# A change to a kernel

A Trainium2 kernel in Tile. Each change is traced through the code before it is run; then its result is given, and at the end why.

## The reference

~~~python
import numpy as np
def setup_inputs():
    m, k, n = 4096, 4096, 4096
    return {
        "a": np.random.randn(m, k).astype(np.float32),
        "b": np.random.randn(k, n).astype(np.float32),
    }
def reference(a: np.ndarray, b: np.ndarray) -> np.ndarray:
    x = np.matmul(a, b)
    return 0.5 * x * (1 + np.tanh(np.sqrt(2 / np.pi) * (x + 0.044715 * x**3)))
import ml_dtypes as _ml_dtypes
import numpy as _np
_setup_inputs, _reference = setup_inputs, reference
def setup_inputs():
    def given(v):
        return v.astype(_np.float32) if getattr(v, "dtype", None) == _np.float64 else v
    return {name: given(v) for name, v in _setup_inputs().items()}
def reference(**inputs):
    out = _reference(**inputs)
    one = not isinstance(out, (tuple, list))
    got = [_np.asarray(v).astype(t) for v, t in zip([out] if one else out, ['float32'])]
    return got[0] if one else tuple(got)
import numpy as _np_drawn
_drawn = setup_inputs
def setup_inputs():
    _np_drawn.random.seed(234168313)
    return _drawn()
~~~

## The kernel

This version passes the check below. Parts that the changes do not touch are left out, as marked.

~~~python
from contextlib import ExitStack
import concourse.bass as bass
import concourse.tile as tile
from concourse import mybir
from concourse._compat import with_exitstack
F32 = mybir.dt.float32
F16 = mybir.dt.float16
BF16 = mybir.dt.bfloat16
U32 = mybir.dt.uint32
I32 = mybir.dt.int32
ACT = mybir.ActivationFunctionType
ALU = mybir.AluOpType
# ... lines 13 to 22 left out
QPH = 4
# ... lines 24 to 36 left out
QUARTER_A = {"1": "11", "2": "12", "4": "22"}
QUARTER_B = {"1": "11", "2": "21", "3": "22"}
MADE = ("5", "6", "7", "4")
RAW = {"P1": "11", "P2": "21", "P3": "22"}
NAMES = ("P1", "P2", "P3", "P4", "P5", "P6", "P7")
BUSY = {"PE": 20.2, "DVE": 15.3, "ACT": 20.4, "POOL": 12.2, "SP": 5.0}
UNDER_WAY = {"POOL": [(0.68, 12.2)] * 4}
LAG = 0.2
MARGIN = 0.6
LANES = 8
BEGIN = 3.0
SPREAD = 1.0
MOVE = {
    "store": 1.365, "fetch": 1.45, "quarter": 1.65, "piece": 1.3, "out": 0.74, "raw_a": 1.32, "raw_b": 0.655,
    "raw_a0": 1.384, "raw_b0": 0.65, "tiny": 0.2, "out_half": 0.3,
}
WEIGHT = {
    "raw_a0": 1.31, "raw_b0": 1.06, "store": 1.71, "fetch": 2.42, "quarter": 2.16, "piece": 2.16, "raw_a": 1.11,
    "raw_b": 1.06, "out": 1.05,
}
COST = {
    "full": 0.861, "double": 1.722, "half": 0.876, "wide": 0.983,
    "sum": 1.19, "sums": 2.28, "sum/2": 0.66, "turn": 1.26, "add": 0.68, "add16": 0.69, "small": 0.35, "stat": 2.2,
    "copy": 0.59, "gelu": 0.63, "zero": 0.33, "wide_copy": 2.0, "part": 0.42, "square": 1.06, "weigh": 0.76, "weigh0": 0.5,
    "POOL": 0.56, "SP": 0.4,
}
EVERY = {
    "sum": 1.14, "sums": 2.2, "sum/2": 0.62, "add": 0.605, "add16": 0.62, "copy": 0.49, "gelu": 0.54, "square": 0.955, "weigh": 0.75, "weigh0": 0.4,
    "part": 0.34, "turn": 1.2,
}
def modes_of(**kw):
    return {name: mode for mode, names in kw.items() for name in names.split()}
CHOICE = {}
EARLIER = {}
N_RAW = 4
RAW_MAKES = {}
RAW_CUT = {1: "P3", 2: "P7 P3", 3: "P3"}
GROUPS = {
    4: modes_of(m="P1 P2 P3 P4 P5 P6 P7"),
    5: modes_of(m="P1 P2 P3 P4 P5 P6 P7"),
    6: modes_of(m="P1 P2 P3 P4 P5 P6 P7"),
    7: modes_of(m="P1 P2 P3 P4 P5 P6 P7"),
    8: modes_of(m="P1 P2 P3 P4 P5 P6 P7"),
    9: modes_of(m="P1 P2 P3 P4 P5 P6 P7"),
    10: modes_of(m="P1 P2 P3 P4 P5 P6 P7"),
    11: modes_of(m="P1 P2 P3 P4 P5 P6 P7"),
    12: modes_of(m="P1 P2 P3 P4 P5 P6 P7"),
    13: modes_of(m="P1 P2 P3 P4 P5 P6 P7"),
    14: modes_of(m="P1 P2 P3 P4 P5 P6 P7"),
    15: modes_of(m="P1 P2 P3 P4 P5 P6 P7"),
}
# ... lines 88 to 93 stand in the diff
WEIGH_TO = 14
TURN3 = 30.0
TEMPS = ()
SLACK = 40.0
TURN_PLAN = (("11", "11", "P1", None), ("21", "12", "S4", None), ("12", "S1", "P5", None), ("22", "S2", "next", "P1"))
BEHIND = 2
FRONT = 3
LEND = (2, 3)
NEAR = 2
CASTS = {(8, 'P2'): ((1, 'P3'),)}
CAST_SLACK = 60.0
CAST_BACK = 9
SLACK2 = 22.0
FIRST_SLACK = 300.0
FIRST_SUMS = 60.0
STORE_SLACK = 20.0
EARLY_STORE = 5.0
LOAD_LEAD = 10.0
GATES = ("12", "22")
LATER = 120.0
LEAD12 = 0.0
TURN_SLACK = 10.0
FILL_SLACK = 15.0
PARK = (6, 10, 14)
TURNS = {6: 2, 10: 3}
ORDER = "10 11 70 71 20 21 60 61 50 51 30 31 40 41"
LATE_WHERE = {"1": "11", "2": "11", "3": "12", "4": "21", "5": "12", "6": "21", "7": "22"}
LATE_B = {"1": "11", "2": "21", "3": "22", "4": "21", "5": "12", "6": "11", "7": "12"}
CHANGED_A = (1, 2, 3)
CHANGED_B = {(nb, name) for nb, pairs in ((0, (4, 10, 14)), (2, (6, 8, 12))) for name in NAMES
             if all(name in GROUPS[g] for g in pairs)}
BANKS = ((1, 0), (0, 2), (1, 1), (0, 3), (0, 0), (0, 1), (1, 2), (1, 3))
SPARES = {0: [14], 1: (6, 7), 2: (6, 7), 3: (6, 7)}
ENERGY = {0: (8, 9), 1: (4, 5), 2: (4, 5), 3: (4, 5)}
EARLY = ()
EARLY_LAST = ("P4",)
LAST_HALVES = True
class Op:
    __slots__ = ("n", "eng", "dur", "fn", "deps", "succ", "key", "left", "ready", "need", "front", "start", "end", "size", "weight", "every")
class Plan:
    def __init__(self):
        self.ops, self.state, self.now, self.alias = [], {}, BUSY["PE"], {}
    def add(self, eng, dur, fn, r=(), w=(), size=0, batch=None, after=(), slack=18.0, weight=1.0, every=None, lead=0.0):
        o = Op()
        o.every = dur if every is None else every
        o.weight = weight
        o.n, o.eng, o.dur, o.fn, o.size = len(self.ops), eng, dur, fn, size
        deps = set(after)
        r, w = self.halves(r), self.halves(w)
        for tok in r:
            st = self.state.setdefault(tok, [[], [], None, ()])
            deps.update(st[0])
            st[1].append(o)
        for tok in w:
            st = self.state.setdefault(tok, [[], [], None, ()])
            if batch is not None and st[2] == batch and not [x for x in st[1] if x is not o]:
                deps.update(st[3])
                st[0].append(o)
                continue
            st[3] = set(st[0]) | {x for x in st[1] if x is not o}
            deps.update(st[3])
            st[0], st[1], st[2] = [o], [], batch
        deps.discard(o)
        o.deps, o.succ, o.key = deps, [], self.now + (slack if eng != "PE" else 0.0)
        for d in deps:
            d.succ.append(o)
        o.need = self.now + (max(slack, SLACK2) if eng != "PE" else 0.0)
        o.key, o.need = (x - EARLIER.get(o.n, 0.0) - lead for x in (o.key, o.need))
        o.left, o.ready = len(deps), 0.0
        self.ops.append(o)
        if eng == "PE":
            self.now += dur
        return o
    def halves(self, toks):
        toks = [self.alias.get(t[:2], t) for t in toks]
# ... lines 169 to 183 left out
    def next_move(self, until):
        while True:
            heads = self.head(self.moved)
            later = [rows[0][2] for rows in self.moving.values() if rows and rows[0][2] > self.moved + 1e-9]
            total = sum(x[3] for x in heads.values())
            step, done = min(later, default=1e30) - self.moved, None
            for q, x in heads.items():
                need = x[1] * total / x[3]
                if need <= step:
                    step, done = need, q
            if self.moved + step > until:
                step, done = until - self.moved, None
# ... lines 196 to 200 left out
            if done is not None:
                return self.moving[done].pop(0)[0], done
            if self.moved >= until:
                return None
    def schedule(self):
        self.keys()
        pe = [o for o in self.ops if o.eng == "PE"]
        engines = sorted({o.eng for o in self.ops} - {"PE"})
        free = {e: BUSY.get(e, 0.0) for e in engines + ["PE"]}
        ready = {e: [] for e in engines}
        self.moving = {q: [[None, x, t, 1.0] for x, t in rows] for q, rows in UNDER_WAY.items()}
        self.moved = 0.0
        out = {e: len(self.moving.get(e, ())) for e in engines}
        n_pe, n_done = 0, 0
        for o in self.ops:
            if not o.left and o.eng != "PE":
                ready[o.eng].append(o)
        def finish(o):
            for s in o.succ:
                s.left -= 1
                late = 0.0 if s.eng == o.eng and not o.size else LAG
                if o.size and s.eng in ("DVE", "ACT"):
                    late += MARGIN
                s.ready = max(s.ready, o.end + late)
                if not s.left and s.eng != "PE":
                    ready[s.eng].append(s)
        while n_done < len(self.ops):
            best, at = None, 1e30
            if n_pe < len(pe) and not pe[n_pe].left:
                at = max(free["PE"], pe[n_pe].ready)
                best = "PE"
            for e in engines:
                if ready[e] and out.get(e, 0) < LANES:
                    t = max(free[e], min(o.ready for o in ready[e]))
# ... lines 235 to 237 left out
            if ended is not None:
                o, q = ended
                out[q] -= 1
                if o is not None:
                    o.end = self.moved + 0.4
# ... lines 243 to 245 left out
                continue
# ... lines 247 to 250 left out
            else:
                def rank(x):
                    return not x.size and x.front > n_pe + FRONT, x.key, x.n
                o = min((x for x in ready[best] if x.ready <= at), key=rank)
                if not o.size:
                    near = [
                        x for x in ready[best] if at < x.ready < at + o.dur
                        and (x.key < min(o.key, at + o.dur) or x.front <= n_pe + NEAR < o.front)
                    ]
                    if near:
                        o = min(near, key=rank)
                        at = max(at, o.ready)
                ready[best].remove(o)
            o.start = at
            free[best] = at + o.every
            n_done += 1
            if o.size:
                self.moving.setdefault(best, []).append([o, o.size, at + o.dur + BEGIN, o.weight])
                out[best] = out.get(best, 0) + 1
                continue
            o.end = at + o.dur
            finish(o)
        while (ended := self.next_move(1e29)) is not None:
            ended[0].end = self.moved + 0.4
    def emit(self):
        self.schedule()
        for o in sorted(self.ops, key=lambda o: (o.start, o.n)):
            o.fn()
def general_path(tc, a, b, out):
    nc = tc.nc
    M, K = a.shape
    _, N = b.shape
    NCHK = K // KC
    a_v = a.rearrange("(x mm) (c g r) -> c g mm x r", mm=Q, g=4, r=RUN)
    b_v = b.rearrange("(c p j) n -> c p j n", p=P, j=NJ)
    with ExitStack() as ctx:
        pool = ctx.enter_context(tc.tile_pool(name="gen", bufs=2))
        psum_pool = ctx.enter_context(tc.tile_pool(name="gps", bufs=2, space=bass.MemoryType.PSUM))
        with tc.For_i(0, N, NC) as n0:
# ... lines 290 to 292 left out
            for t in range(M // P):
                at = pool.tile([P, NCHK, NJ, P], BF16, name="gA", tag="gA")
                for c in range(NCHK):
# ... lines 296 to 300 left out
                    nc.vector.transpose(
                        at[:, c, :, :].rearrange("p j (mb q) -> p j mb q", q=Q),
                        s.rearrange("p mb (q j) -> p j mb q", j=NJ),
# ... lines 304 to 321 left out
):
# ... lines 323 to 352 left out
    def cell(x):
        if x < 16:
            t = b_phys[x // 4, x // 2 % 2].rearrange("p x y -> p (x y)")
        elif x < 24:
            t = sums[(x - 16) // 2]
        else:
            t = stages[(x - 24) // 2].rearrange("p x r -> p (x r)")
        return t[:, (x % 2) * CELL : (x % 2 + 1) * CELL]
# ... lines 361 to 395 left out
        dst = dst.bitcast(U32).rearrange("p jj (mb q) -> p jj mb q", q=Q)
# ... lines 397 to 400 left out
    def raw_b(nb, quad, slot, c, h=None):
        return raw_b_to(chunk(slot * 4 + 2 * c).rearrange("p (j n) -> p j n", n=NC), nb, quad, c, h)
    def raw_b_to(t, nb, quad, c, h=None):
# ... lines 404 to 417 left out
    def weigh_row(dst, src, to=None):
        nc.scalar.activation(src if to is None else to, src, ACT.Square, accum_out=dst)
    def weigh_first(quad, c, xs, to=None):
# ... lines 421 to 498 left out
    groups = []
    for mb, order in enumerate(ROWS):
        groups += [(mb, nb) for nb in order]
    LAST = len(groups) - 1
    def place(gi, i, ih, jh):
        mb, nb = groups[gi]
        r0 = ih * MH + mb * TM + i * P
        c0 = jh * NH + nb * NC
        return r0, c0
    before = {}
    for n, whats in ((0, "A11_0a B12_0a A11_0b B12_0b T11_0a T11_0r T11_0s W11_0"),):
        for what in whats.split():
            half = what[-1] == "0" and what != "A11_0"
            if what[0] == "W":
                before.setdefault(n, []).append((weigh_first, (what[1:3], int(what[4]), range(NX))))
                continue
# ... lines 515 to 521 left out
    def first_steps():
        warm()
        table = pool.tile([P, 1], F32, name="table", tag="table")
        nc.vector.memset(table[:, :], 0.0)
        nc.scalar.activation(table[:, :], table[:, :], ACT.Gelu_apprx_tanh)
        for n in range(N_DIRECT):
            for fn, args in before.get(n, ()):
                fn(*args)
            plain(n)
    plan = Plan()
    zeros = pool.tile([P, 1], F32, name="zero", tag="zero")
    free_cells, free_small = [], []
    def pe(s, i, fn, r, cost="full"):
        return plan.add("PE", COST[cost], fn, r=r, w=[("p", s, i)])
    def dve(cost, fn, r, w, **kw):
        return plan.add("DVE", COST[cost], fn, r=r, w=w, every=EVERY.get(cost), **kw)
    def act(cost, fn, r, w, **kw):
        return plan.add("ACT", COST[cost], fn, r=r, w=w, every=EVERY.get(cost), **kw)
    def dma(queue, dst, src, r, w, what, **kw):
        eng = {"POOL": nc.gpsimd, "SP": nc.sync}[queue]
        if what == "unit":
            what = "fetch" if queue == "POOL" else "store"
        weight = WEIGHT.get(what, 1.0)
        return plan.add(queue, COST[queue], lambda: eng.dma_start(out=dst, in_=src), r=r, w=w, size=MOVE[what] * SPREAD,
                        weight=weight, **kw)
    def c(x):
        return ("c", x)
    taken = [0]
    def choice(n):
        taken[0] += 1
        return min(CHOICE.get(taken[0], 0), n - 1)
    def new_cell():
        return free_cells.pop(choice(len(free_cells)))
    def new_unit():
        got = []
        for _ in range(2):
            pairs = [k for k, x in enumerate(free_cells) if x ^ 1 in free_cells[:k]]
            x = free_cells[pairs[choice(len(pairs))]] & ~1
            free_cells.remove(x)
            free_cells.remove(x + 1)
            got += [x, x + 1]
        return got
# ... lines 564 to 590 left out
        elif f in lent:
# ... lines 592 to 596 left out
    UNIT, PIECE = {}, {}
    def unit(nb, name):
        if (nb, name) not in UNIT:
# ... lines 600 to 602 left out
    def piece(nb, name, p):
        if (nb, name, p) not in PIECE:
# ... lines 605 to 607 left out
    def store_unit(nb, name, q, x, after=(), slack=18.0):
        dma("SP", unit(nb, name)[:, q, :], cell(x), [c(x)], [("u", nb, name, q)], "unit", after=after, slack=slack)
# ... lines 610 to 631 left out
    def a_quarter(src, q):
        if src[0] == "raw":
            t = a_phys[src[1], q // 2].rearrange("p x y -> p (x y)")
            return t[:, (q % 2) * CELL : (q % 2 + 1) * CELL], [("a", src[1], q // 2, h) for h in (0, 1)]
        x = src[1][q]
        return cell(x), [c(x)]
# ... lines 638 to 644 left out
    def combine2(dst, wtok, x, y, op, cost="sum", after=(), slack=18.0):
        (xa, xt), (ya, yt) = x, y
        def fn():
            nc.vector.tensor_tensor(out=dst, in0=xa, in1=ya, op=ALU.add if op > 0 else ALU.subtract)
        return dve(cost, fn, [*xt, *yt], wtok, after=after, slack=slack)
    def copy_quarter(x, src, q):
        ap, toks = a_quarter(src, q)
        act("wide_copy", lambda: nc.scalar.copy(out=cell(x), in_=ap), toks, [c(x)])
    def block(cells, op, x, y, qs=range(QPH)):
        for q in qs:
            combine2(cell(cells[q]), [c(cells[q])], a_quarter(x, q), a_quarter(y, q), op)
# ... lines 656 to 662 left out
    def quarter_pe(s, i, a_op, b_cell, start):
        ap, at = a_op
        def fn():
            products(bank(s, i), ap, cell(b_cell), start, True, i)
        pe(s, i, fn, [*at, c(b_cell)])
    def quarters(s, a_of, b_of, fresh, done=None, used=None):
        def quarter(q):
            a_op, x = a_of(q), b_of(q)
            for i in range(RT):
                quarter_pe(s, i, a_op, x, fresh and q == 0)
                if q == QPH - 1 and done:
                    done(i)
            if used:
                used(q, x)
        return [lambda q=q: quarter(q) for q in range(QPH)]
    def unsplit(*args):
        run(quarters(*args))
    def run(*lists):
        for row in zip(*lists):
            for fn in row:
                fn()
# ... lines 684 to 688 left out
        z.first = z.last = True
# ... lines 690 to 696 left out
    def part_pe(z, p):
# ... lines 698 to 705 left out
        for r in range(2):
            i = 2 * h + r
            def fn(i=i, r=r):
# ... lines 709 to 720 left out
    def copy_part(dst, src, cost="part"):
# ... lines 722 to 785 left out
    def stages_of(z, done=None, ready=None):
        z.ready = ready
# ... lines 788 to 803 left out
    def made_here(unit_cells, release=lambda p: None, ends=lambda: None):
        def quarter(kw):
# ... lines 806 to 817 left out
        at = {"1": "11", "2": "21", "3": "22", "4": "21", "5": "11", "6": "11", "7": "12"}
# ... lines 819 to 827 left out
    def made_beside(unit_cells):
        got = {}
        def quarter(kw):
# ... lines 831 to 835 left out
        def put(p, x, y, old=None):
# ... lines 837 to 858 left out
    def fetch_whole(nb, name):
        cells = new_unit()
        first = (nb, name) in FROM_INPUT and (nb, name) not in UNIT
# ... lines 862 to 873 left out
    def made_split(nb, name):
        cells = fetch_whole(nb, name)
# ... lines 876 to 878 left out
    def made_stored(nb, name):
        cells = fetch_whole(nb, name)
        got = {}
        def quarter(kw):
# ... lines 883 to 915 left out
    def out_of(gi, i, ih, jh, f, later=None):
        t = sm(f)
        act("gelu", lambda: nc.scalar.activation(t, t, ACT.Gelu_apprx_tanh), [("f", f)], [("f", f)])
        if later is None:
            store_out(gi, i, ih, jh, f)
        else:
            later.append(lambda after: store_out(gi, i, ih, jh, f, after))
    def store_out(gi, i, ih, jh, f, after=()):
# ... lines 924 to 927 left out
    def out_from(gi, i, ih, jh, s):
        f = new_small()
        act("gelu", lambda: nc.scalar.activation(sm(f), bank(s, i), ACT.Gelu_apprx_tanh),
            [], [("f", f), ("p", s, i)])
        store_out(gi, i, ih, jh, f)
    def copy_out(s, i, f=None):
        f = new_small() if f is None else f
        act("copy", lambda: nc.scalar.copy(out=sm(f), in_=bank(s, i)), [], [("f", f), ("p", s, i)])
        return f
    def add_bank(f, s, i, g=None):
        g = f if g is None else g
        dve("add", lambda: nc.vector.tensor_tensor(out=sm(g), in0=bank(s, i), in1=sm(f), op=ALU.add),
            [("f", f)], [("f", g), ("p", s, i)])
        return g
    def into_bank(f, s, i):
        dve("add", lambda: nc.vector.tensor_tensor(out=bank(s, i), in0=bank(s, i), in1=sm(f), op=ALU.add),
            [("f", f)], [("p", s, i)])
# ... lines 945 to 947 left out
    def turn_quad(mb, quad, slot, pairs, own=False, after=()):
        ih, kh = int(quad[0]) - 1, int(quad[1]) - 1
        n = NX // 2
        t = rows[ih]
        for h in range(2):
            k = pairs[next_stage[0] % len(pairs)]
            next_stage[0] += 1
            s = chunk(k).rearrange("p (x r) -> p x r", r=CH * RUN)
            toks = [c(k), c(k + 1)]
            x0 = (ih * MH + mb * TM) // Q + h * n
            batch = (mb, quad, h)
            for g in range(4):
                dma("POOL", s[g * Q : (g + 1) * Q, :, :], a_v[kh, g, :, x0 : x0 + n, :], [], toks,
                    "raw_a", batch=batch, slack=TURN_SLACK if own else TURN3, after=after)
            for cc in range(CH):
                src = s.rearrange("p x (c r) -> p c x r", c=CH)[:, cc]
                x = slice(h * n, (h + 1) * n)
                dst, out_toks = a_rows(slot, cc, h)
                dve("turn", lambda dst=dst, x=x, src=src: transpose(dst, x, src), toks, out_toks,
                    slack=TURN_SLACK if own else TURN3)
            f = None if own else WEIGH_TO
            inplace = f is None
            for x in range(n):
                r = h * n + x
                act("weigh", lambda x=x, r=r, s=s, f=f: nc.scalar.activation(
                    s[:, x, :] if f is None else small[f].bitcast(F16)[:, : 2 * RUN], s[:, x, :], ACT.Square,
                    accum_out=t[:, kh, r : r + 1]),
                    [] if inplace else toks, [("rows", ih), *(toks if inplace else [("f", f)])],
                    batch=("w", mb, quad, h), slack=SLACK)
        if (mb, ih) in seen_rows:
            dve("small", lambda: nc.vector.tensor_reduce(
                out=stats["a"][:, (2 * mb + ih) * NX : (2 * mb + ih + 1) * NX],
                in_=t.rearrange("p k x -> p x k"), axis=AX.X, op=ALU.add,
            ), [("rows", ih)], [("sa", mb, ih)], slack=60.0)
        seen_rows.add((mb, ih))
    def load_raw(nb, quad, slot):
        got = []
        for cc in range(CH):
# ... lines 986 to 989 left out
    energy, kept_changed = {}, set()
    def cast_unit(nb, name, after=()):
        for cc in range(CH):
# ... lines 993 to 1000 left out
    def square(slot, nb, quad, xs=range(8), by_dve=False, lead=0.0):
        half = quad[1]
        for x in xs:
            cx = slot * 4 + x // 2
            src = cell(cx)[:, (x % 2) * W : (x % 2 + 1) * W]
            first = (nb, half) not in energy
            if first:
                f = energy[nb, half] = ENERGY[nb][int(half) - 1]
            else:
                f = spare(nb)
            t = small[f].bitcast(BF16)[:, :W]
            if by_dve:
                dve("sum/2", lambda t=t, src=src: nc.vector.tensor_tensor(out=t, in0=src, in1=src, op=ALU.mult),
                    [c(cx)], [("f", f)], slack=60.0, lead=lead)
            else:
                act("square", lambda t=t, src=src: nc.scalar.activation(t, src, ACT.Square), [c(cx)], [("f", f)],
                    slack=60.0, lead=lead)
            if not first:
                e = energy[nb, half]
                u = small[e].bitcast(BF16)[:, :W]
                dve("add16", lambda t=t, u=u: nc.vector.tensor_tensor(out=u, in0=u, in1=t, op=ALU.add),
                    [("f", f)], [("f", e)], slack=60.0, lead=lead)
    energy["n"] = 0
    checks = iter(range(2 * NNB))
    def weigh_b(nb):
        for half in "12":
            k, e = next(checks), energy[nb, half]
            f = spare(nb)
            def fn(k=k, e=e, f=f):
                t, u = small[e].bitcast(BF16)[:, :W], small[f].bitcast(BF16)[:, :W]
                pair_ = t.rearrange("p (e m) -> p e m", e=2)
                nc.vector.tensor_tensor(out=u[:, :NC], in0=pair_[:, 0, :], in1=pair_[:, 1, :], op=ALU.add)
                nc.vector.transpose(u[:, NC:], u[:, :NC])
                nc.vector.tensor_reduce(
                    out=stats["b"][:, k * NX : (k + 1) * NX],
                    in_=u[:, NC:].rearrange("p (x q) -> p x q", q=Q), axis=AX.X, op=ALU.add,
                )
            dve("stat", fn, [("f", e), ("w0",)], [("f", f), ("sb", k)], slack=60.0)
    SB, SA, ST = (18, 19, 20, 21), (22, 23, 16, 17), (12, 13, 14, 15)
    slots = {"a": dict(a_slot), "b": dict(b_slot1)}
    def raw(quad):
        return ("raw", slots["a"][quad])
    def blk(cells):
        return ("blk", cells)
    def slot_cells(slot):
        return tuple(slot * 4 + q for q in range(QPH))
# ... lines 1047 to 1072 left out
        got = {}
# ... lines 1074 to 1085 left out
    def fetch_of(nb, name, make):
        if (nb, name) in FROM_INPUT and (nb, name) not in UNIT:
            cells = fetch_whole(nb, name)
        elif not make:
            return (lambda q: fetch_unit(nb, name, q)), (lambda q, x: free_cells.append(x))
        else:
            cells = [fetch_unit(nb, name, q) for q in range(QPH)]
# ... lines 1093 to 1095 left out
    def c11_direct(gi, X, Y):
        def seed(i):
            act("copy", lambda: nc.scalar.copy(out=bank(Y, i), in_=bank(X, i)), [], [("p", X, i), ("p", Y, i)])
        return seed
    def raw_group(gi, keep_units, makes, fetch=(), next_nb=None, turn=None, pending=None, ends=None):
        cut = RAW_CUT.get(gi, "").split()
        mb, nb = groups[gi]
        X, Y = 0, 1
        sl = dict(slots["b"])
        s11, s12, s21, s22 = (slot_cells(sl[x]) for x in ("11", "12", "21", "22"))
        def keep_(name, cells, qs=range(QPH)):
            for q in qs:
                if name not in keep_units or (nb, name) in FROM_INPUT:
                    continue
                if (nb, name) in CHANGED_B and q < 2:
                    continue
                store_unit(nb, name, q, cells[q], behind.get((gi, name), ()))
                if (nb, name) in CHANGED_B:
                    kept_changed.add((nb, name))
                    t = new_cell()
                    combine2(cell(t), [c(t)], (cell(cells[q]), [c(cells[q])]), (cell(cells[q - 2]), [c(cells[q - 2])]), -1)
                    store_unit(nb, name, q - 2, t, behind.get((gi, name), ()))
                    free_cells.append(t)
# ... lines 1119 to 1136 left out
        first = quarters(X, lambda q: a_quarter(raw("11"), q), lambda q: s11[q], True, c11_direct(gi, X, Y), t1)
# ... lines 1138 to 1164 left out
        def t2(q, x):
            combine2(cell(s11[q]), [c(s11[q])], (cell(s22[q]), [c(s22[q])]), (cell(s11[q]), [c(s11[q])]), -1)
            keep_("P6", s11, (q,))
            block(s2, -1, blk(SA), raw("11"), (q,))
            combine2(cell(s21[q]), [c(s21[q])], (cell(s21[q]), [c(s21[q])]), (cell(s11[q]), [c(s11[q])]), -1)
            keep_("P4", s21, (q,))
# ... lines 1171 to 1179 left out
        def u2(i):
            u[i] = copy_out(X, i)
            if "P7" in cut:
                v[i] = new_small()
                add_bank(u[i], Y, i, v[i])
        def s4(q, x):
            block(s2, -1, raw("12"), blk(s2), (q,))
# ... lines 1187 to 1203 left out
        def here(cells):
# ... lines 1205 to 1209 left out
        def c12(i):
            f = v if v else u
            add_bank(f[i], Y, i)
            out_of(gi, i, 0, 1, f[i])
# ... lines 1214 to 1226 left out
        later_, after = None, lambda: load_next("22", "22")
        if "P7" in cut:
# ... lines 1229 to 1240 left out
            else:
                unsplit(Y, lambda q: a_quarter(blk(s2), q), lambda q: s22[q], True, c12)
                after()
        else:
            unsplit(X, lambda q: a_quarter(s3, q), lambda q: s12[q], False, u3)
            load_next("21", "12")
            if "P3" in cut:
                for i in range(RT):
                    add_bank(u[i], Y, i)
                if turn:
                    free_cells.extend(SB)
                run(p4(X, False, p4_out), third())
                if turn:
                    for x in SB:
                        free_cells.remove(x)
                p4_ends()
                load_next("12", "21")
            else:
                run(p4(X, False, p4_out))
                p4_ends()
                load_next("12", "21")
                unsplit(Y, lambda q: a_quarter(blk(s2), q), lambda q: s22[q], False, c12)
            after()
        if next_nb is not None:
            slots["b"] = {"11": sl["11"], "21": sl["12"], "12": sl["21"], "22": sl["22"]}
        if turn:
# ... lines 1267 to 1272 stand in the diff
        for x in EXTRA:
            free_cells.remove(x)
            for h in range(2):
                f = len(small)
                small.append(cell(x)[:, h * W : (h + 1) * W].bitcast(F32))
                drop_small(f)
                for r in range(2):
                    st = plan.state[("f", f, r)] = [[], [], None, ()]
                    for y in range(2):
                        old = plan.state.get(("c", x, y))
                        if old:
                            st[0] += old[0]
                            st[1] += old[1]
    at = {}
    def fill(name, op, x, y):
        for q in range(QPH):
# ... lines 1289 to 1301 stand in the diff
                        dma("POOL", dst, src, [], toks, "raw_b", batch=("bl", nb, name, cc))
                    for q in (2 * cc, 2 * cc + 1) if STORE_AT.get((nb, name)) == ga else ():
                        if cc or (nb, name) not in CHANGED_B:
                            store_unit(nb, name, q, cells[q])
                else:
                    for q in (2 * cc, 2 * cc + 1):
                        fetch_unit_to(nb, name, q, cells[q])
        on_hand.update((nb, name) for nb in nbs if STORE_AT.get((nb, name)) == ga)
        fetched_by[name] = [o for o in plan.ops[begun:] if o.eng == "POOL"]
        return got
    fetched_by = {}
    on_hand, carried = set(), []
    def late_pair(ga, turn):
        gs = sorted((ga, ga + 1), key=lambda g: groups[g][1] % 2 == 0)
        nbs = [groups[g][1] for g in gs]
        mb = groups[ga][0]
        last = ga + 1 == LAST
        fresh_block = groups[ga - 1][0] != mb
        def change(quads):
            for quad in quads if mb in CHANGED_A and fresh_block else ():
                (x, _), (y, toks) = (a_inner(at[quad], hk) for hk in ("11", "21"))
                combine2(y, toks, a_inner(at[quad], "11"), (y, toks), -1, slack=FILL_SLACK)
        change(("11",))
        source = {"P1": at["11"]}
# ... lines 1326 to 1365 left out
        def split_pair(name, done):
# ... lines 1367 to 1384 left out
            def part(p, r):
# ... lines 1386 to 1390 left out
                def fn():
# ... lines 1392 to 1576 left out
        if ga in PARK:
# ... lines 1578 to 1581 left out
        if ga in PARK:
# ... lines 1583 to 1595 left out
        got = []
# ... lines 1597 to 1602 left out
    def first_group():
        X, Y = 0, 1
        junk = stats["b"].bitcast(F16)
        S = {quad: slot_cells(b_slot[quad]) for quad in b_slot}
        place_a = {("21", 0): 26, ("12", 0): 24, ("22", 0): 18, ("11", 1): 26, ("21", 1): 22, ("22", 1): 24, ("12", 1): 26}
        def a_tok(quad, cc, hs=(0, 1)):
# ... lines 1609 to 1613 left out
        def load_a_(quad, cc, lead=0.0):
# ... lines 1615 to 1625 left out
        def plain_pe(quad, oa, ob, s, start):
            sa, sb = plain_operands(oa, ob)
            got = []
            for i in range(RT):
                def fn(i=i):
# ... lines 1631 to 1637 left out
        def half_pe(s, a_of, b_cells, start, by_q=False):
# ... lines 1639 to 1645 left out
            for i in range(RT):
                ops = [a_of(q) for q in (2, 3)]
                def fn(i=i, ops=ops):
                    for k in range(2):
                        products(bank(s, i), ops[k][0], cell(b_cells[k]), start and k == 0, k == 1, i)
                pe(s, i, fn, [*ops[0][1], *ops[1][1], c(b_cells[0]), c(b_cells[1])], "double")
                yield i
        def tb(dst, x, y, op=-1, **kw):
            for d, x_, y_ in zip(dst, x, y):
                combine2(cell(d), [c(d)], (cell(x_), [c(x_)]), (cell(y_), [c(y_)]), op, slack=FIRST_SUMS, **kw)
        outs = []
        def finish(f, i, ih, jh, s, add=True):
            if add:
                add_bank(f, s, i)
                out_of(0, i, ih, jh, f, outs)
# ... lines 1661 to 1663 left out
                r0, c0 = place(0, i, ih, jh)
                dma("SP", out[r0 : r0 + P, c0 : c0 + NC], sm(f), [("f", f)], [], "out")
        def send(n, after=()):
            for fn in outs[:n]:
                fn(after)
            del outs[:n]
        def keep_t(name, cells, qs, after=(), slack=STORE_SLACK):
            for q, x in zip(qs, cells):
                store_unit(0, name, q, x, after, slack=slack)
        k12, k21, k22 = (KEPT[q] for q in ("12", "21", "22"))
        spares_1 = views(10) + views(11)
        SPARES[0][:] = [14, *spares_1]
        load_b_("11", 0)
        load_a_("21", 0)
        plain_pe("11", "11", "11", X, True)
        square(b_slot["12"], 0, "12", range(4), SQ["12"])
        square(b_slot["11"], 0, "11", range(4), SQ["11"])
        load_a_("12", 0)
        load_b_("22", 0)
        for ks, ob in ((k21, "11"), (k22, "12")):
            first = plain_pe("21" if ob == "11" else "22", "21", ob, Y, True)
            for i in range(RT):
                copy_out(Y, i, ks[i])
        load_b_("21", 0)
        load_a_("22", 0, 395.0)
        plain_pe("12", "12", "22", Y, True)
        for i in range(RT):
            add_bank(k12[i], Y, i)
# ... lines 1692 to 1694 left out
        plain_pe("11", "12", "21", X, False)
        xs = views(20) + views(21)
        for i in range(RT):
            copy_out(X, i, xs[i])
# ... lines 1699 to 1701 left out
        plain_pe("21", "22", "21", Y, True)
        for i in range(RT):
            add_bank(k21[i], Y, i)
        plain_pe("22", "22", "22", Y, True)
        for i in range(RT):
            add_bank(k22[i], Y, i)
        square(b_slot["22"], 0, "22", range(4), SQ["22"])
        square(b_slot["21"], 0, "21", range(4), SQ["21"])
        lo, hi = slice(0, 2), slice(2, 4)
        tb(S["11"][lo], S["12"][lo], S["11"][lo])
        tb(S["12"][lo], S["22"][lo], S["12"][lo])
        gate = load_a_("12", 1)[-1:]
        square(b_slot["11"], 0, "11", range(4, 8), lead=65.0)
        square(b_slot["12"], 0, "12", range(4, 8), lead=65.0)
        load_b_("21", 1)
        keep_t("P7", S["12"][lo], (0, 1), gate, EARLY_STORE)
        for i in half_pe(X, lambda q: a_quarter(raw("11"), q), S["11"][hi], True):
            add_bank(xs[i], X, i)
        t1 = (18, 19)
        for q in (2, 3):
            a21, toks = a_quarter(raw("21"), q)
            combine2(cell(SA[q]), [c(SA[q])], (a21, toks), a_quarter(raw("22"), q), 1)
        tb(t1, S["12"][hi], S["11"][hi])
        keep_t("P5", t1, (2, 3), gate)
        for i in half_pe(Y, lambda q: a_quarter(blk(SA), q), t1, True, True):
            add_bank(k12[i], Y, i)
            add_bank(k22[i], Y, i)
        s2 = (22, 23)
        s2_of = lambda q: (cell(s2[q - 2]), [c(s2[q - 2])])
        for q in (2, 3):
            combine2(*s2_of(q), a_quarter(blk(SA), q), a_quarter(raw("11"), q), -1)
        tb(S["11"][hi], S["22"][hi], t1)
        for i in half_pe(X, s2_of, S["11"][hi], False, True):
            act("copy", lambda i=i: nc.scalar.copy(out=bank(Y, i), in_=bank(X, i)), [], [("p", X, i), ("p", Y, i)])
        for q in (2, 3):
            a21, toks = a_quarter(raw("21"), q)
            combine2(a21, toks, a_quarter(raw("11"), q), (a21, toks), -1)
        tb(S["12"][hi], S["22"][hi], S["12"][hi])
        keep_t("P7", S["12"][hi], (2, 3), (), EARLY_STORE)
        for i in half_pe(X, lambda q: a_quarter(raw("21"), q), S["12"][hi], False):
            finish(k22[i], i, 1, 1, X)
        send(1)
        tb(S["22"][lo], S["22"][lo], S["11"][lo])
        keep_t("P6", S["22"][lo], (0, 1), (), EARLY_STORE)
        for q in (2, 3):
            combine2(*s2_of(q), a_quarter(raw("12"), q), s2_of(q), -1)
# ... lines 1748 to 1760 left out
        first = load_raw(1, "11", slots["b"]["11"])
# ... lines 1762 to 1774 left out
        got = {quad: load_raw(1, quad, slots["b"][quad]) for quad in ("21", "12", "22")}
# ... lines 1776 to 1781 left out
    def final_checks():
# ... lines 1783 to 1790 left out
        stat = [("sa", mb, ih) for mb in range(NMB) for ih in range(2)] + [("sb", k) for k in range(2 * NNB)]
        dve("stat", lambda: gather(s), stat, [("seen",)])
        dma("SP", d[:, :], s[:, :], [("seen",)], [("seen_d",)], "tiny")
        for f in (0, 3):
            dma("SP", row[f], d.rearrange("(o p) f -> o p f", o=1)[:, :, f : f + 3], [("seen_d",)],
                [("f", fs[f])], "tiny")
        said.update(row=row, fs=fs, t=t, flag=flag)
    def final_answer():
        row, fs, t, flag = (said[x] for x in ("row", "fs", "t", "flag"))
        dve("stat", lambda: verdict(row, t, flag), [("f", fs[f]) for f in (0, 3)], [("flag",)],
            after=[o for o in plan.ops if o.eng == "PE"][-1:])
        free_small.extend(fs.values())
    def final_read():
# ... lines 1804 to 1806 left out
                flag[0:1, 0:1], min_val=0, max_val=1,
                skip_runtime_bounds_check_because="a comparison's result",
            )
        plan.add("ALL", 5.0, read, r=[("flag",)], after=[o for o in plan.ops if o.eng == "PE"][-1:])
    with tc.manual_schedule():
        nc.vector.memset(zeros[:, :], 0.0)
        first_steps()
# ... lines 1814 to 1820 stand in the diff
        at.update({"S1": blk(SA), "S2": blk(SB)})
        more_smalls()
        for x in TEMPS:
            free_cells.remove(x)
        temps.extend(TEMPS)
        for gi in range(N_RAW, LAST, 2):
            if gi + 1 == LAST:
                final_checks()
            late_pair(gi, TURNS.get(gi))
        plan.emit()
# ... lines 1831 to 1837 left out
def kernel(**inputs):
# ... lines 1839 to 1845 left out
    for name in _INS:
# ... lines 1847 to 1850 left out
        args.append(nc.dram_tensor(f"in_{name}_dram", a.shape, _mybir.dt.from_np(a.dtype), kind="ExternalInput").ap())
    for i, (shape, dtype) in enumerate(_OUTS):
        dt = _mybir.dt.from_np(_np.dtype(dtype))
        args.append(nc.dram_tensor(f"out_{i}_dram", shape, dt, kind="ExternalOutput").ap())
# ... lines 1855 to 1857 left out
    got = tuple(r.results[0][f"out_{i}_dram"] for i in range(len(_OUTS)))
    return got[0]
~~~

## The check

Each version is built for the chip and then run in the instruction-level simulator with its race detector on. The run must end, and the outputs must be finite and agree with the reference within bounds. A version can fail by a data race, a semaphore race, a deadlock, NaN or inf, wrong values, a read of memory that it has not written, or a refusal by the build. The simulator fills memory that was never written with NaN and refuses most reads of bytes that still belong to an earlier tile. Tile gives a tile its slot at its first write; tiles of one tag take their slots in the order in which the code first writes them, while other ready work may be reordered; a deadlock over slots is found when the kernel is built.

## Change 1, to the kernel above

~~~diff
--- before.py
+++ after.py
@@ -88,6 +88,7 @@
 SQ = {"12": True, "11": True, "22": False, "21": True}
 ROWS = ((0, 1, 2, 3), (3, 0, 1, 2), (3, 0, 1, 2), (3, 0, 1, 2))
 EXTRA = (13, 14, 15)
+STAY = ((3, "P1"),)
 FROM_INPUT = ((0, 'P1'), (0, 'P2'), (0, 'P3'), (1, 'P2'), (1, 'P3'), (3, 'P3'))
 STORE_AT = {(0, 'P1'): 4, (0, 'P3'): 4, (0, 'P2'): 4, (1, 'P2'): 14}
 OWN = True
@@ -1267,6 +1268,95 @@
             old = slots["a"]
             slots["a"] = {"11": old["21"], "12": old["11"], "21": old["12"], "22": old["22"]}
         return later_
+    resident = {}
+    def last_raw(gi, keep_units, turn, pending):
+        mb, nb = groups[gi]
+        X, Y = 0, 1
+        sl = dict(slots["b"])
+        s11, s12, s21, s22 = (slot_cells(sl[x]) for x in ("11", "12", "21", "22"))
+        stays = [x for x in ("P1", "P2") if (nb, x) in STAY]
+        both_stay = "P2" in stays
+        def keep_(name, cells, qs=range(QPH)):
+            for q in qs:
+                if name not in keep_units or (nb, name) in FROM_INPUT:
+                    continue
+                if (nb, name) in CHANGED_B and q < 2:
+                    continue
+                store_unit(nb, name, q, cells[q])
+                if (nb, name) in CHANGED_B:
+                    kept_changed.add((nb, name))
+                    t = new_cell()
+                    combine2(cell(t), [c(t)], (cell(cells[q]), [c(cells[q])]), (cell(cells[q - 2]), [c(cells[q - 2])]), -1)
+                    store_unit(nb, name, q - 2, t)
+                    free_cells.append(t)
+        def to(dst, x, y, q):
+            combine2(cell(dst[q]), [c(dst[q])], (cell(x[q]), [c(x[q])]), (cell(y[q]), [c(y[q])]), -1)
+        square(sl["11"], nb, "11")
+        keep_("P1", s11)
+        first = quarters(X, lambda q: a_quarter(raw("11"), q), lambda q: s11[q], True, c11_direct(gi, X, Y))
+        run(pending[0](), first)
+        pending[1]()
+        for q in range(QPH):
+            copy_quarter(SB[q], raw("21"), q)
+        for x in ST:
+            free_cells.remove(x)
+        turn_quad(turn, "11", raw("21"), (ST[0], ST[2]))
+        square(sl["12"], nb, "12")
+        for q in range(QPH):
+            to(s12, s12, s11, q)
+        keep_("P5", s12)
+        keep_("P2", s21)
+        square(sl["21"], nb, "21")
+        unsplit(Y, lambda q: a_quarter(raw("12"), q), lambda q: s21[q], False, lambda i: out_from(gi, i, 0, 0, Y))
+        square(sl["22"], nb, "22")
+        keep_("P3", s22)
+        def t2(q, x):
+            to(s12, s22, s12, q)
+            keep_("P6", s12, (q,))
+            block(SA, -1, blk(SA), raw("11"), (q,))
+            if not both_stay:
+                to(s21, s12, s21, q)
+                keep_("P4", s21, (q,))
+        unsplit(Y, lambda q: a_quarter(blk(SA), q), lambda q: s12[q], True, None, t2)
+        turn_quad(turn, "12", raw("11"), (ST[0], ST[2]))
+        weigh_b(nb)
+        u, v = {}, {}
+        def u2(i):
+            u[i] = copy_out(X, i)
+            v[i] = copy_out(Y, i)
+        def s4(q, x):
+            block(SA, -1, raw("12"), blk(SA), (q,))
+            if not both_stay:
+                to(s12, s12, s11, q)
+                keep_("P7", s12, (q,))
+        unsplit(X, lambda q: a_quarter(blk(SA), q), lambda q: s12[q], False, u2, s4)
+        turn_quad(turn, "21", raw("12"), (ST[0], ST[2]))
+        def c12(i):
+            add_bank(u[i], Y, i)
+            out_of(gi, i, 0, 1, u[i])
+        def t34(q, x):
+            if both_stay:
+                to(s22, s12, s11, q)
+                keep_("P7", s22, (q,))
+                to(s12, s12, s21, q)
+                keep_("P4", s12, (q,))
+        unsplit(Y, lambda q: a_quarter(blk(SA), q), lambda q: s22[q], False, c12, t34)
+        s7, s4_ = (s22, s12) if both_stay else (s12, s21)
+        if not both_stay:
+            free_cells.extend(s22)
+        def c22(i):
+            add_bank(v[i], X, i)
+            out_of(gi, i, 1, 1, v[i])
+        unsplit(X, lambda q: a_quarter(blk(SB), q), lambda q: s7[q], False, c22)
+        free_cells.extend(s7)
+        unsplit(X, lambda q: a_quarter(raw("22"), q), lambda q: s4_[q], False, lambda i: out_from(gi, i, 1, 0, X))
+        turn_quad(turn, "22", raw("22"), (ST[0], ST[2]))
+        free_cells.extend(s4_)
+        resident[nb, "P1"] = s11
+        if both_stay:
+            resident[nb, "P2"] = s21
+        old = slots["a"]
+        slots["a"] = {"11": old["21"], "12": old["11"], "21": old["12"], "22": old["22"]}
     temps = []
     parked = [[dram_pool.tile([P, NC], F32, name="park", tag=f"park{s}{i}") for i in range(RT)] for s in range(2)]
     def more_smalls():
@@ -1289,13 +1379,22 @@
             dst, toks = a_quarter(at[name], q)
             combine2(dst, toks, a_quarter(at[x], q), a_quarter(at[y], q), op, slack=FILL_SLACK)
     def whole_pair(ga, nbs, name):
-        a, b = new_unit(), new_unit()
-        got = [[a[2 * s], a[2 * s] + 1, b[2 * s], b[2 * s] + 1] for s in range(2)]
+        here = [resident.pop((nb, name), None) for nb in nbs]
+        if any(here):
+            a = new_unit()
+            got = [list(x) if x else a for x in here]
+        else:
+            a, b = new_unit(), new_unit()
+            got = [[a[2 * s], a[2 * s] + 1, b[2 * s], b[2 * s] + 1] for s in range(2)]
         begun = len(plan.ops)
         for cc in range(CH):
             for s, nb in enumerate(nbs):
                 cells = got[s]
-                if (nb, name) in FROM_INPUT and (nb, name) not in on_hand:
+                if here[s]:
+                    for q in (2 * cc, 2 * cc + 1) if STORE_AT.get((nb, name)) == ga else ():
+                        if cc or (nb, name) not in CHANGED_B:
+                            store_unit(nb, name, q, cells[q])
+                elif (nb, name) in FROM_INPUT and (nb, name) not in on_hand:
                     t = wide_of(cells[2 * cc])
                     toks = [c(cells[2 * cc]), c(cells[2 * cc + 1])]
                     for dst, src in raw_b_to(t, nb, RAW[name], cc):
@@ -1814,7 +1913,7 @@
         ends = first_group()
         pending = raw_group(1, NAMES, RAW_MAKES.get(1, ()), next_nb=2, ends=ends)
         pending = raw_group(2, NAMES, RAW_MAKES.get(2, ()), next_nb=3, pending=pending)
-        raw_group(3, NAMES, (), turn=1, pending=pending)
+        last_raw(3, NAMES, 1, pending)
         free_cells.extend(ST)
         free_small.extend((4, 5, 6, 7, 14))
         at.update({quad: raw(quad) for quad in ("11", "12", "21", "22")})
~~~

### Trace

1. Hunks in order.
 - Hunk 1 adds `STAY = ((3, "P1"),)`.
 - Hunk 2 adds `resident` and `last_raw(gi, keep_units, turn, pending)`. It touches cells of the four B slots, SA, SB and ST, PSUM sets X=0 and Y=1, raw A slots, small tiles, DRAM units and `slots["a"]`.
 - Hunk 3 lets `whole_pair` take cells from `resident` and allocate one unit instead of two.
 - Hunk 4 replaces `raw_group(3, NAMES, (), turn=1, pending=pending)` with `last_raw(3, NAMES, 1, pending)`.

2. Hunk 1. For gi=3, `groups[3]` is (0, 3) from ROWS, so nb=3. `stays` becomes ["P1"] and `both_stay` is False. The `if not both_stay` arms are the ones that run.

3. Which scheme do the operands follow? The first group gives it. `tb(t1, S["12"][hi], S["11"][hi])` is T1 = B12 - B11. `tb(S["11"][hi], S["22"][hi], t1)` is T2 = B22 - T1. `tb(S["12"][hi], S["22"][hi], S["12"][hi])` is T3 = B22 - B12. SA is A21 + A22 = S1, S2 = SA - A11, and A21 is rewritten as A11 - A21 = S3. S4 = A12 - S2. With these:
 - C11 = A11·B11 + A12·B21
 - U2 = A11·B11 + S2·T2
 - C12 = U2 + S1·T1 + S4·B22
 - C22 = U2 + S3·T3 + S1·T1
 - C21 = U2 + S3·T3 + A22·(B21 - T2)

 The last term checks by expansion on the B11 part. T2 holds +B11 and T3 holds none. U2 gives A11·B11 + (A21 + A22 - A11)·B11 = (A21 + A22)·B11. C21 must hold A21·B11 only, so the A22 term must contribute -A22·B11. Hence its operand is B21 - T2 and not T2 - B21.

4. X and Y in `last_raw`. `first` puts A11·B11 in X, and `c11_direct` copies it to Y. `unsplit(Y, raw("12"), s21, False, ...)` adds A12·B21, and `out_from(gi, i, 0, 0, Y)` writes C11. The seed in Y has start False, so has_written bits must be set, as the Trainium skill's PSUM page says: engine writes leave bits alone, and a matmul without the flag adds only where the bit is set. Earlier matmuls wrote Y's columns, and nothing printed between the copy and this product clears them. `pending[0]()` runs beside `first`, but its printed use of the banks is incomplete. The c11_direct copy declares a write on both banks, so the plan orders it.

5. T1: `to(s12, s12, s11, q)` is s12 - s11 = B12 - B11. Each original B block is squared before being overwritten: `square(sl["11"]...)`, `square(sl["12"]...)` before `to`, and s21 and s22 before t2. The energies keep their source.

6. Y fresh = SA·s12 = S1·T1. After quarter q, t2 runs `to(s12, s22, s12, q)`, which is B22 - T1 = T2. `block(SA, -1, blk(SA), raw("11"), (q,))` is S2. Is SA[q] overwritten before all four i have read it? `quarter(q)` registers the RT reads first and then calls `used`, and the token list orders the write behind them. Closed.

7. Next in t2, for q = 0..3: `to(s21, s12, s21, q)`. The body of `to` is `combine2(cell(dst), (cell(x)), (cell(y)), -1)` and combine2 does in0=x, in1=y, subtract. So s21 = s12 - s21 = T2 - B21. The parallel line in `raw_group` is `combine2(cell(s21[q]), ..., (cell(s21[q])...), (cell(s11[q])...), -1)` with s11 just set to `s22 - s11` = T2, so it gives B21 - T2. Do the signs differ? Yes: the new one is the negative of the old one.

8. Could T1 have the other sign in `raw_group`, where its computation is left out? Then s22 - s11 would be B22 + B12 - B11, which is not T2 and does not fit the first group's stored P6. That closes against the doubt.

9. U2 and the rest. X += S2·T2 gives U2, and `u2` copies X to u and Y (S1·T1) to v. In s4, SA = A12 - S2 = S4, and `to(s12, s12, s11, q)` = T2 - B11 = B22 - B12 = T3. Y += S4·s22, and c12 adds u: C12 correct. `s7, s4_` = (s12, s21). X += SB·T3. SB is a copy of raw("21") taken before `turn_quad(turn, "11", raw("21"), ...)`, and that slot held S3 if the first group's rewrite covers both halves; the lo half's lines are left out. c22 adds v: C22 correct.

10. C21: `unsplit(X, lambda q: a_quarter(raw("22"), q), lambda q: s4_[q], False, lambda i: out_from(gi, i, 1, 0, X))`. The bank can only accumulate, so X = U3 + A22·(T2 - B21). `out_from` applies Gelu straight to the bank, and no subtraction follows. Could raw("22") be stored negated? The first group forms SA as `a_quarter(raw("22"), q)` with op 1 and needs S1 = A21 + A22, so it is plain there. No printed line negates it. The C21 blocks of group 3 are therefore off by 2·A22·(T2 - B21), of the same size as the result.

11. A second effect is independent of the sign convention. `keep_("P4", s21, (q,))` stores T2 - B21 in `unit(3, "P4")`, since (3,"P4") is in neither FROM_INPUT nor CHANGED_B. Groups 1 and 2 still run `raw_group`, whose unit P4 is B21 - T2. GROUPS 4 to 15 give every product mode m for every group, so the same later code meets both signs. Either nb 3 or nb 1 and 2 would be wrong, whatever late_pair does with the sign.

12. Hunk 3. groups[4] and groups[5] are nb 3 and 0, sorted to (3, 0). `here` = [s11, None] and `a` is one unit of four cells, so got = [s11's cells, a]. s11 is never overwritten in `last_raw` and never put in free_cells, so it still holds B11. nb 0 loads from the input. Later pops return None, and the old allocation is used. No fault there.

13. Cell and A-slot accounting. s22, s12 and s21 are each extended once after their last registered reader; ST is removed inside and extended after the call. more_smalls then removes 13 to 15, which are present. The slot map {"11": old 21, "12": old 11, "21": old 12, "22": old 22} matches the four `turn_quad` targets. Each raw slot's last reader is registered before its reload.

14. Race and build. All new accesses go through combine2, dve, act, pe and dma with declared tokens, the helpers of the old path. SBUF in-place subtraction runs through the same vector call, and no new pool tag appears. The count of free small tiles cannot be formed from printed lines.

15. Does the run's own verdict catch or redirect it? Its inputs are the energy sums of raw A and B, which are unaffected by P4.

16. Weighing. The sign of P4 in `to(s21, s12, s21, q)` is met on every schedule, gives finite output, and spoils C21 in group 3. Step 11 adds a clash in later groups. Nothing printed shows an earlier race, hang or refusal. The forecast is finite wrong values.

Verdict before the run: it gives wrong values (chance of passing: 4 in 100).

### Result

The version gave wrong values.

~~~text
output 0 (4096, 4096): relative error 6.274e-01 (under 2e-2 is asked for); farthest at (3656, 1957): 799.6992797851562 for -0.0
~~~

## Trying a fix

Steps 7, 10 and 11 found this. Row 3656, column 1957 lies in C21 of mb 3, nb 3, a later group fed by the stored P4 of step 11; 6.274e-01 fits four such blocks, mb 0 to 3. The unused `both_stay` arm has the same slip.

~~~diff
--- before.py
+++ after.py
@@ -1316,5 +1316,5 @@
             block(SA, -1, blk(SA), raw("11"), (q,))
             if not both_stay:
-                to(s21, s12, s21, q)
+                to(s21, s21, s12, q)
                 keep_("P4", s21, (q,))
         unsplit(Y, lambda q: a_quarter(blk(SA), q), lambda q: s12[q], True, None, t2)
@@ -1339,5 +1339,5 @@
                 to(s22, s12, s11, q)
                 keep_("P7", s22, (q,))
-                to(s12, s12, s21, q)
+                to(s12, s21, s12, q)
                 keep_("P4", s12, (q,))
         unsplit(Y, lambda q: a_quarter(blk(SA), q), lambda q: s22[q], False, c12, t34)
~~~

Swapping the inputs makes s21 equal B21 - T2, for the product in group 3 and for the stored unit alike. The cells, tokens and costs stay the same, so no new race, space need or ordering arises. For random blocks the flipped sign in four of 64 output blocks predicts a relative error near 0.63, which leaves little room for a second numerical fault. A pass is likely. Chance of passing: 95 in 100.

The patched version passed the check.

The pass, in the simulator and not on a chip, confirms that the swap in the arm that runs cures the fault. It gives up nothing of the change and adds no order. The `both_stay` swap was not tested, because that arm does not run with `STAY = ((3, "P1"),)`. That later groups read the stored P4 rests on left-out lines; the size of the error supports it.

## Why change 1 failed

The deciding rule is in the code: `combine2` computes in0 minus in1, so `to(dst, x, y, q)` gives x minus y, and a product that is only added into bank X needs the final sign in its operands. Before the change, `raw_group` passed s21 first and T2 second and stored the result as P4; the change passed them the other way round. That the product of `raw_group` reads the same cells, and that its s11 holds T1 before t2 subtracts it from s22, rests on left-out lines. A chip would compute the same wrong sums, since this is arithmetic and not timing (not run).

The trace in hindsight. The forecast of wrong values was right, and by the real cause. Step 7 decided it, by comparing the operand order with `raw_group`; step 10 carried the sign to C21. Step 11 left open which nb would suffer in later groups; the result points to nb 3, so the later code wants B21 - T2. Step 4 on `pending` and step 9 on S3 rest partly on left-out lines. The patched version changes none of the lines that those steps rest on, and it passed, so those doubts hid no fault that the check finds.

To carry over. When a Strassen-like product sequence is rewritten, expand each operand's sign against the bank it accumulates into, and against every other producer of the same stored unit.
